# Dense FFN down projection rewritten as three float32r products with hi/lo operand splits, w2 slabs reshaped, and the layer-1 sum of squares made to follow the residual update tile by tile

A Trainium2 kernel in raw Bass, reviewed for correctness before it was run.

## The reference

~~~python
import math
import jax, jax.numpy as jnp
from jax import lax
import numpy as np
D_MODEL = 1024
BATCH = 1
SEQ = 256
DEPTH = 2
GRID_W = 64
CTX_LEN = 256
Q_BLOCK = 128
ROPE_THETA = 10000.0
NORM_EPS = 1e-6
MLA_HEADS = 8
MLA_Q_LORA = 384
MLA_KV_LORA = 256
MLA_NOPE = 64
MLA_ROPE = 32
MLA_V = 64
MLA_SCALE = (MLA_NOPE + MLA_ROPE) ** -0.5
GQA_HEADS = 8
GQA_KV_HEADS = 2
GQA_GROUP = GQA_HEADS // GQA_KV_HEADS
GQA_HEAD_DIM = 64
GQA_SCALE = GQA_HEAD_DIM ** -0.5
FFN_DENSE = 2816
N_EXPERTS = 8
TOP_K = 2
FFN_EXPERT = 3584
N_DENSE = (DEPTH + 1) // 2
N_MOE = DEPTH // 2
IN_SIZES = (MLA_Q_LORA, MLA_KV_LORA, MLA_ROPE,
            GQA_HEADS * GQA_HEAD_DIM, GQA_KV_HEADS * GQA_HEAD_DIM, GQA_KV_HEADS * GQA_HEAD_DIM,
            D_MODEL, D_MODEL)
D_IN = sum(IN_SIZES)
kernel_name = 'hybrid_mla_gqa_moe_prefix_ctx_trunk'
def rms_norm(x, g):
    xf = x.astype(jnp.float32)
    y = xf * lax.rsqrt(jnp.mean(xf * xf, axis=-1, keepdims=True) + NORM_EPS)
    return (y * g.astype(jnp.float32)).astype(x.dtype)
def modulate(h, shift, scale):
    return h * (1 + scale) + shift
def split_cols(y, sizes):
    offs, s = [], 0
    for n in sizes[:-1]:
        s += n
        offs.append(s)
    return jnp.split(y, offs, axis=-1)
def axial_rope_tables(n_ctx, n_lat, dim):
    half = dim // 2
    inv = ROPE_THETA ** (-(jnp.arange(half // 2, dtype=jnp.float32) * 2.0) / half)
    rows = n_lat // GRID_W
    t = jnp.arange(rows * GRID_W)
    row = (t // GRID_W).astype(jnp.float32)
    col = (t % GRID_W).astype(jnp.float32)
    zeros = jnp.zeros((n_ctx, half // 2), jnp.float32)
    ang_r = jnp.concatenate([zeros, row[:, None] * inv], axis=0)[:, None, :]
    ang_c = jnp.concatenate([zeros, col[:, None] * inv], axis=0)[:, None, :]
    return (jnp.cos(ang_r), jnp.sin(ang_r), jnp.cos(ang_c), jnp.sin(ang_c))
def _rotate(xa, cos, sin):
    x1, x2 = jnp.split(xa, 2, axis=-1)
    cos = cos.astype(xa.dtype)
    sin = sin.astype(xa.dtype)
    return jnp.concatenate([x1 * cos - x2 * sin, x1 * sin + x2 * cos], axis=-1)
def rope_2d(x, tabs):
    cos_r, sin_r, cos_c, sin_c = tabs
    half = x.shape[-1] // 2
    return jnp.concatenate([_rotate(x[..., :half], cos_r, sin_r),
                            _rotate(x[..., half:], cos_c, sin_c)], axis=-1)
def attn_blocks(q, k, v, scale):
    b, s, kh, g, dk = q.shape
    nb = s // Q_BLOCK
    qb = jnp.moveaxis(q.reshape(b, nb, Q_BLOCK, kh, g, dk), 1, 0)
    def one_block(q_blk):
        logits = jnp.einsum('bqhgd,bkhd->bhgqk', q_blk, k,
                            preferred_element_type=jnp.float32) * scale
        p = jax.nn.softmax(logits, axis=-1).astype(v.dtype)
        return jnp.einsum('bhgqk,bkhe->bqhge', p, v)
    out = lax.map(one_block, qb)
    return jnp.moveaxis(out, 0, 1).reshape(b, s, kh * g, v.shape[-1])
def attend(q, k, v, n_ctx, latent_only, scale):
    lat = attn_blocks(q[:, n_ctx:], k, v, scale)
    if latent_only:
        return lat
    ctx_out = attn_blocks(q[:, :n_ctx], k[:, :n_ctx], v[:, :n_ctx], scale)
    return jnp.concatenate([ctx_out, lat], axis=1)
def token_mixer(h, n_ctx, latent_only, w_in, q_norm_g, w_qb, kv_norm_g, w_kvb,
                gqa_q_g, gqa_k_g, w_o_mla, w_o_gqa, w_out, tabs_mla, tabs_gqa):
    b, t, _ = h.shape
    q_c, kv_c, k_pe, q_g, k_g, v_g, gate_mla, gate_gqa = split_cols(h @ w_in, IN_SIZES)
    q = (rms_norm(q_c, q_norm_g) @ w_qb).reshape(b, t, MLA_HEADS, MLA_NOPE + MLA_ROPE)
    q = jnp.concatenate([q[..., :MLA_NOPE], rope_2d(q[..., MLA_NOPE:], tabs_mla)], axis=-1)
    kv = (rms_norm(kv_c, kv_norm_g) @ w_kvb).reshape(b, t, MLA_HEADS, MLA_NOPE + MLA_V)
    k_pe = rope_2d(k_pe[:, :, None, :], tabs_mla)
    k = jnp.concatenate([kv[..., :MLA_NOPE],
                         jnp.broadcast_to(k_pe, (b, t, MLA_HEADS, MLA_ROPE))], axis=-1)
    v = kv[..., MLA_NOPE:]
    qg = rope_2d(rms_norm(q_g.reshape(b, t, GQA_HEADS, GQA_HEAD_DIM), gqa_q_g), tabs_gqa)
    qg = qg.reshape(b, t, GQA_KV_HEADS, GQA_GROUP, GQA_HEAD_DIM)
    kg = rope_2d(rms_norm(k_g.reshape(b, t, GQA_KV_HEADS, GQA_HEAD_DIM), gqa_k_g), tabs_gqa)
    vg = v_g.reshape(b, t, GQA_KV_HEADS, GQA_HEAD_DIM)
    start = n_ctx if latent_only else 0
    t_out = t - start
    o_mla = attend(q[:, :, :, None, :], k, v, n_ctx, latent_only, MLA_SCALE)
    o_mla = o_mla.reshape(b, t_out, MLA_HEADS * MLA_V) @ w_o_mla
    o_gqa = attend(qg, kg, vg, n_ctx, latent_only, GQA_SCALE)
    o_gqa = o_gqa.reshape(b, t_out, GQA_HEADS * GQA_HEAD_DIM) @ w_o_gqa
    merged = (jax.nn.sigmoid(gate_mla[:, start:]) * o_mla
              + jax.nn.sigmoid(gate_gqa[:, start:]) * o_gqa)
    return merged @ w_out
def swiglu(h, w1, w3, w2):
    return (jax.nn.silu(h @ w1) * (h @ w3)) @ w2
def moe_swiglu(h, router, w1, w3, w2):
    logits = (h @ router).astype(jnp.float32)
    top_val, top_idx = lax.top_k(logits, TOP_K)
    top_w = jax.nn.softmax(top_val, axis=-1)
    combine = jnp.sum(jax.nn.one_hot(top_idx, N_EXPERTS, dtype=jnp.float32) * top_w[..., None],
                      axis=-2).astype(h.dtype)
    y = jnp.zeros_like(h)
    for e in range(N_EXPERTS):
        y = y + combine[..., e:e + 1] * swiglu(h, w1[e], w3[e], w2[e])
    return y
def setup_inputs(seed: int = 0) -> dict:
    key = jax.random.key(seed)
    k = jax.random.split(key, 32)
    f32 = jnp.float32
    def w(i, shape, fan_in, s=1.0):
        return jax.random.normal(k[i], shape, f32) * (s * fan_in ** -0.5)
    def gain(i, shape):
        return 1.0 + 0.1 * jax.random.normal(k[i], shape, f32)
    D = D_MODEL
    return {
        'x': jax.random.normal(k[0], (BATCH, SEQ, D), f32),
        'c': jax.random.normal(k[1], (BATCH, D), f32),
        'ctx': jax.random.normal(k[2], (BATCH, CTX_LEN, D), f32),
        'c_ctx': jax.random.normal(k[3], (D,), f32),
        'w_ada': w(4, (DEPTH, D, 6 * D), D, 0.5),
        'b_ada': 0.1 * jax.random.normal(k[5], (DEPTH, 6 * D), f32),
        'norm1_g': gain(6, (DEPTH, D)),
        'norm2_g': gain(7, (DEPTH, D)),
        'w_in': w(8, (DEPTH, D, D_IN), D),
        'mla_q_norm_g': gain(9, (DEPTH, MLA_Q_LORA)),
        'mla_w_qb': w(10, (DEPTH, MLA_Q_LORA, MLA_HEADS * (MLA_NOPE + MLA_ROPE)), MLA_Q_LORA),
        'mla_kv_norm_g': gain(11, (DEPTH, MLA_KV_LORA)),
        'mla_w_kvb': w(12, (DEPTH, MLA_KV_LORA, MLA_HEADS * (MLA_NOPE + MLA_V)), MLA_KV_LORA),
        'gqa_q_norm_g': gain(13, (DEPTH, GQA_HEAD_DIM)),
        'gqa_k_norm_g': gain(14, (DEPTH, GQA_HEAD_DIM)),
        'w_o_mla': w(15, (DEPTH, MLA_HEADS * MLA_V, D), MLA_HEADS * MLA_V),
        'w_o_gqa': w(16, (DEPTH, GQA_HEADS * GQA_HEAD_DIM, D), GQA_HEADS * GQA_HEAD_DIM),
        'w_out': w(17, (DEPTH, D, D), D),
        'dense_w1': w(18, (N_DENSE, D, FFN_DENSE), D),
        'dense_w3': w(19, (N_DENSE, D, FFN_DENSE), D),
        'dense_w2': w(20, (N_DENSE, FFN_DENSE, D), FFN_DENSE),
        'moe_router': w(21, (N_MOE, D, N_EXPERTS), D),
        'moe_w1': w(22, (N_MOE, N_EXPERTS, D, FFN_EXPERT), D),
        'moe_w3': w(23, (N_MOE, N_EXPERTS, D, FFN_EXPERT), D),
        'moe_w2': w(24, (N_MOE, N_EXPERTS, FFN_EXPERT, D), FFN_EXPERT),
        'final_norm_g': gain(25, (D,)),
    }
def reference(x, c, ctx, c_ctx, w_ada, b_ada, norm1_g, norm2_g, w_in,
              mla_q_norm_g, mla_w_qb, mla_kv_norm_g, mla_w_kvb,
              gqa_q_norm_g, gqa_k_norm_g, w_o_mla, w_o_gqa, w_out,
              dense_w1, dense_w3, dense_w2, moe_router, moe_w1, moe_w3, moe_w2,
              final_norm_g):
    b, n_lat, d = x.shape
    n_ctx = ctx.shape[1]
    tabs_mla = axial_rope_tables(n_ctx, n_lat, MLA_ROPE)
    tabs_gqa = axial_rope_tables(n_ctx, n_lat, GQA_HEAD_DIM)
    silu_c = jax.nn.silu(c)
    silu_cc = jax.nn.silu(c_ctx)
    for l in range(DEPTH):
        last = l == DEPTH - 1
        mod_lat = (silu_c @ w_ada[l] + b_ada[l]).reshape(b, 1, 6, d)
        mod_ctx = (silu_cc @ w_ada[l] + b_ada[l]).reshape(1, 1, 6, d)
        sh1_l, sc1_l, g1_l, sh2_l, sc2_l, g2_l = [mod_lat[:, :, i] for i in range(6)]
        sh1_c, sc1_c, g1_c, sh2_c, sc2_c, g2_c = [mod_ctx[:, :, i] for i in range(6)]
        h = jnp.concatenate([modulate(rms_norm(ctx, norm1_g[l]), sh1_c, sc1_c),
                             modulate(rms_norm(x, norm1_g[l]), sh1_l, sc1_l)], axis=1)
        mix = token_mixer(h, n_ctx, last, w_in[l], mla_q_norm_g[l], mla_w_qb[l],
                          mla_kv_norm_g[l], mla_w_kvb[l], gqa_q_norm_g[l], gqa_k_norm_g[l],
                          w_o_mla[l], w_o_gqa[l], w_out[l], tabs_mla, tabs_gqa)
        x = x + g1_l * mix[:, -n_lat:]
        if not last:
            ctx = ctx + g1_c * mix[:, :n_ctx]
        h2_lat = modulate(rms_norm(x, norm2_g[l]), sh2_l, sc2_l)
        if last:
            h2 = h2_lat
        else:
            h2 = jnp.concatenate([modulate(rms_norm(ctx, norm2_g[l]), sh2_c, sc2_c), h2_lat], axis=1)
        if l % 2 == 0:
            f = swiglu(h2, dense_w1[l // 2], dense_w3[l // 2], dense_w2[l // 2])
        else:
            f = moe_swiglu(h2, moe_router[l // 2], moe_w1[l // 2], moe_w3[l // 2], moe_w2[l // 2])
        x = x + g2_l * f[:, -n_lat:]
        if not last:
            ctx = ctx + g2_c * f[:, :n_ctx]
    return rms_norm(x, final_norm_g)
_drawn_inputs = setup_inputs
def setup_inputs(seed=0):
    import zlib
    import numpy as np
    out = dict(_drawn_inputs(seed))
    spreads = {}
    factors = {'norm1_g': 5.36,
     'mla_q_norm_g': 8.0,
     'mla_kv_norm_g': 4.551,
     'gqa_q_norm_g': 8.0,
     'gqa_k_norm_g': 7.912}
    for name, (base, spread) in spreads.items():
        noise = np.random.default_rng([zlib.crc32(name.encode()), seed]).standard_normal(out[name].shape)
        drawn = base * np.exp(spread * noise) if base else spread * noise
        out[name] = __import__('jax').numpy.asarray(drawn.astype(out[name].dtype))
    for name, factor in factors.items():
        out[name] = (out[name] * factor).astype(out[name].dtype)
    return out
~~~

## The kernel before

This version passed the check below.

Parts that the change does not touch are left out, as marked.

~~~python
from contextlib import ExitStack
import numpy as np
import concourse.bass as bass
from concourse import mybir
F32 = mybir.dt.float32
F32R = mybir.dt.float32r
I32 = mybir.dt.int32
ALU = mybir.AluOpType
ACT = mybir.ActivationFunctionType
AX = mybir.AxisListType
P = 128
D = 1024
KD = D // P
LAT = 256
CTX = 256
TOK = CTX + LAT
NT = TOK // P
DEPTH = 2
EPS = 1e-6
QL, KVL, ROPE, NOPE, VD = 384, 256, 32, 64, 64
HM, HG, HKV, HD = 8, 8, 2, 64
DK = NOPE + ROPE
MLA_SCALE = DK ** -0.5
GQA_SCALE = HD ** -0.5
FFN = 2816
FT = FFN // P
NE = 8
FE = 3584
FET = FE // P
GRID_W = 64
THETA = 10000.0
C_Q, C_KV, C_PE, C_QG, C_KG, C_VG = 0, QL, QL + KVL, QL + KVL + ROPE, QL + KVL + ROPE + HG * HD, QL + KVL + ROPE + HG * HD + HKV * HD
C_GA = C_VG + HKV * HD
C_GB = C_GA + D
IN_SLABS = [(0, 192, True), (192, 192, True), (C_KV, KVL + ROPE, False), (C_KG, 2 * HKV * HD, False),
            (C_QG, 256, True), (C_QG + 256, 256, True)]
SLAB_KG = 3
ADA_PARTS, ADA_COLS = 3, 2048
RING = 6
SLOT = 2304
STEP_F = 512
STEPS = FE // STEP_F
G = 64
H = G // 2
GROUPS = [(H,), (G,), (P,), (P, H), (P, G), (P, G, G)]
MAXG = LAT // G
COUNT = 12
V_L = 64
V_CC, V_C, V_FIN, V_QN, V_KVN, V_GQ, V_GK = 128, 136, 144, 152, 158, 162, 164
V_ROWS = 166
# ... lines 51 to 54 left out
_UNITS = NT * (HM + HG)
LAYER_COUNTS = dict(
# ... lines 57 to 72 left out
def slab_list(a):
# ... lines 74 to 82 left out
    for l in range(DEPTH):
        for s, (c, n, _) in enumerate(IN_SLABS):
            add("in", cols(a["w_in"][l], c, n))
            if l == 0:
                for part, k in ada_in(s):
                    ada(0, part, k)
        add("qb", cols(a["mla_w_qb"][l], 0, HM * DK))
        add("kvb", cols(a["mla_w_kvb"][l], 0, HM * (NOPE + VD)))
        for jj in range(KD // 2):
            add("wo", cols(a["w_o_mla"][l], jj * 256, 256), cols(a["w_o_gqa"][l], jj * 256, 256))
            add("ga", cols(a["w_in"][l], C_GA + jj * 256, 256))
            add("gb", cols(a["w_in"][l], C_GB + jj * 256, 256))
        for s in range(4):
            add("out", cols(a["w_out"][l], s * 256, 256))
        if l == 0:
            for s in range(FT // 2):
                add("w1", cols(a["dense_w1"][0], s * 256, 256))
                add("w3", cols(a["dense_w3"][0], s * 256, 256))
                for part, k in ada_ffn(s):
                    ada(1, part, k)
            for h in range(2):
                for f in range(0, FT, 4):
                    n = min(4, FT - f)
                    add("w2", a["dense_w2"][0].rearrange("(f p) n -> p f n", p=P)[:, f:f + n, h * 512:h * 512 + 512])
    return out
def build(nc, a, out_dram):
    slabs = slab_list(a)
    n_slabs = len(slabs)
    with ExitStack() as ctx:
        def sb(name, shape, dt=F32):
            return ctx.enter_context(nc.sbuf_tensor(name, shape, dt))
        sems = {}
        def sem(name):
            if name not in sems:
                sems[name] = ctx.enter_context(nc.semaphore(name))
            return sems[name]
        def before_layer(name, l):
            return LAYER_COUNTS[name] if l else 0
        ring = [sb(f"ring{i}", [P, SLOT]) for i in range(RING)]
        x_res = sb("x_res", [P, NT, D])
        v_gqa = sb("v_gqa", [P, NT, HKV * HD])
        sizes = dict(R_mem=13312, hT_mem=KD * TOK, z_mem=NT * C_VG, q_mem=NT * HM * DK, v_mem=NT * HM * VD,
                     k_mem=NT * HM * DK)
        def layout(stack, tensors):
            return [stack.enter_context(nc.sbuf_tensor(name, shape, dt)) for name, shape, dt in tensors]
        with ExitStack() as stack:
            R_mem, hT_mem, z_mem, q_mem, v_mem, k_mem = layout(stack, [(n, [P, size], F32) for n, size in sizes.items()])
        with ExitStack() as stack:
            _, w_parts_12, hT_hi, hT_lo, w_parts_0 = layout(stack, [
                ("under_ffn", [P, sizes["R_mem"]], F32), ("w_parts_12", [P, 2, 2, KD, P], F32R),
                ("hT_hi", [P, KD, TOK], F32R), ("hT_lo", [P, KD, TOK], F32R),
                ("w_parts_0", [P, 1, 2, KD, P], F32R)])
        S_AT = 10240
        _, he_parts, _, e_parts, gTe_parts, _ = layout(ctx, [
            ("under_experts", [P, S_AT], F32), ("he_parts", [P, 2, KD, P], F32R),
            ("under_experts_2", [P, sizes["R_mem"] - S_AT - 2 * KD * P + sizes["hT_mem"]], F32),
            ("e_parts", [P, 3, 2, 2048], F32R),
            ("gTe_parts", [P, 2, 4, P], F32R),
            ("under_experts_3", [P, sum(sizes[n] for n in ("z_mem", "q_mem", "v_mem", "k_mem")) - 6 * 2048 - 8 * P], F32)])
        view = lambda mem, off, **dims: mem[:, off:off + int(np.prod(list(dims.values())))].rearrange(
            "p (" + " ".join(dims) + ") -> p " + " ".join(dims), **dims)
        v_mla = view(v_mem, 0, t=NT, c=HM * VD)
        hT = view(hT_mem, 0, k=KD, t=TOK)
        z = view(z_mem, 0, t=NT, c=C_VG)
        xn = view(z_mem, 0, t=NT, c=D)
        oT = view(z_mem, 0, j=KD, t=TOK)
        q_tm = view(q_mem, 0, t=NT, c=HM * DK)
        o_tm = view(q_mem, 0, b=2, c=2 * HM * VD)
        sig = view(q_mem, 0, b=4, c=TOK)
        mg_t = view(q_mem, 4 * TOK, b=2, c=TOK)
        k_tm = view(k_mem, 0, t=NT, c=HM * DK)
        probs = view(k_mem, 0, b=2, c=TOK)
        probsT = view(k_mem, 2 * TOK, b=2, c=TOK)
        add_t = view(k_mem, 0, c=512)
        silu_t = view(k_mem, 512, b=2, c=TOK)
        qT = view(R_mem, 0, h=HM, t=TOK)
        kT = view(R_mem, 4096, h=HM, t=TOK)
# ... lines 160 to 168 left out
        SPAN = 2 * LAT + LAT
# ... lines 170 to 173 left out
        CT = view(hT_mem, 0, g=MAXG, t=LAT)
# ... lines 175 to 224 left out
        ps = ctx.enter_context(nc.psum_tensor("ps", [P, 8, 512], F32))
# ... lines 226 to 234 left out
        def by_count(eng, count, body, lo=0, hi=len(GROUPS) - 1):
# ... lines 236 to 239 left out
            with eng.If(count < sum(GROUPS[mid]) + 1):
                by_count(eng, count, body, lo, mid)
            with eng.Else():
                by_count(eng, count, body, mid + 1, hi)
        class Groups:
# ... lines 245 to 248 left out
                self.inc = COUNT // self.n
                self.starts = [sum(widths[:g]) for g in range(self.n)]
                banks = [1 if w == G else 2 for w in widths]
                self.bank = [sum(banks[:g]) for g in range(self.n)]
                self.banks = sum(banks)
        HI_STEP, LO_STEP = RING, RING + 1
        HI_EXPERT, LO_EXPERT = 1 + STEPS * HI_STEP, 1 + STEPS * LO_STEP
        UP_BANK, TURN_BANK = (0, 7, 0), (6, 7, 6)
        ff_slab = {n: [i for i, (name, _) in enumerate(slabs) if name == n] for n in ("w1", "w3")}
        def ff_weights(n):
            f, m = divmod(n, 2)
            i = ff_slab[("w1", "w3")[m]][f // 2]
            w = ring[i % RING][:, 0:KD * 256].rearrange("p (k n) -> p k n", k=KD)[:, :, tk(f % 2)]
            parts = w_parts_0[:, 0] if n % 3 == 0 else w_parts_12[:, n % 3 - 1]
            return i, w, parts[:, 0], parts[:, 1]
        block = ctx.enter_context(nc.Block())
        @block.sync
        def _(sp):
            for i, (name, parts) in enumerate(slabs):
                if i >= RING:
                    sp.wait_ge(slab_used, i - RING + 1)
                off = 0
                for src in parts:
                    _, k, n = src.shape
                    dst = ring[i % RING][:, off:off + k * n].rearrange("p (k n) -> p k n", k=k)
                    sp.dma_start(dst, src).then_inc(loaded[i % RING], 16)
                    off += k * n
            w1 = a["moe_w1"][0].rearrange("e (k p) n -> p (e k) n", p=P)
            w3 = a["moe_w3"][0].rearrange("e (k p) n -> p (e k) n", p=P)
            w2 = a["moe_w2"][0].rearrange("e (f p) n -> p (e f) n", p=P)
            with sp.Fori(0, NE) as e:
                with sp.Fori(0, STEPS) as s:
                    for j in range(RING):
                        slot = (n_slabs + j) % RING
                        sp.wait_ge(slab_used, (e * STEPS + s) * RING + (n_slabs + j - RING + 1))
                        if j < 4:
                            src = (w1, w3)[j // 2][:, bass.ds(e * KD + 4 * (j % 2), 4), bass.ds(s * STEP_F, STEP_F)]
# ... lines 286 to 288 left out
                        dst = ring[slot][:, 0:2048].rearrange("p (k n) -> p k n", k=k)
                        sp.dma_start(dst, src).then_inc(loaded[slot], 16)
            for t in range(2):
                sp.wait_ge(sem("out_ready"), t + 1)
# ... lines 293 to 326 left out
        CONSTS = 8
        @block.tensor
        def _(pe):
            at = [0]
            spent = [0]
            def release(mm):
                if spent[0]:
                    mm.then_inc(slab_used, spent[0])
                    spent[0] = 0
            def slab():
                i = at[0]
                at[0] += 1
                pe.wait_ge(loaded[i % RING], load_count[i])
                views, o = [], 0
                for src in slabs[i][1]:
# ... lines 342 to 345 left out
            def ada(l, part, k, bank):
# ... lines 347 to 356 left out
                if k == KD - 1:
# ... lines 358 to 363 left out
                    mm.then_inc(sem("adaT_psum"), 1)
            def h_transpose(l, which, tiles):
                pe.wait_ge(sem(f"xn_ready{which}"), before_layer(f"xn_ready{which}", l) + len(tiles))
                for k in range(KD):
                    if k >= 4:
                        pe.wait_ge(sem(f"ht_taken{which}_{k % 2}"), before_layer(f"ht_taken{which}_{k % 2}", l) + (k - 4) // 2 + 1)
                    for t in tiles:
                        mm = pe.transpose(ps[:, k % 4, tk(t)], xn[:, t, tk(k)], ident[:, :])
                        if t != tiles[-1]:
                            release(mm)
                    mm.then_inc(sem(f"ht_psum{which}"), 1)
                for par in range(2):
                    pe.wait_ge(sem(f"ht_taken{which}_{par}"), before_layer(f"ht_taken{which}_{par}", l) + KD // 2)
            def rows(l, col, banks, name):
                for b, (c, kk) in zip(banks, [(c, kk) for c in col for kk in range(2)]):
# ... lines 379 to 400 left out
            for l in range(DEPTH):
# ... lines 402 to 568 left out
                if l == 0:
                    for s in range(FT // 2):
                        slab(), slab()
                        for j in range(2):
                            f = 2 * s + j
                            b = 2 * (f % 2)
                            if f >= 2:
                                pe.wait_ge(sem("gT_ready"), f - 1)
                            for m in range(2):
                                _, _, w_hi, w_lo = ff_weights(2 * f + m)
                                pe.wait_ge(sem("w_split"), 2 * f + m + 1)
                                for k in range(KD):
                                    if f == 0 and m == 0:
                                        pe.wait_ge(sem("h_split"), k + 1)
                                    mm = pe.matmul(ps[:, b + m, :], w_hi[:, k, :], hT_hi[:, k, :], start=(k == 0), stop=False)
                                    if k == 0:
                                        release(mm)
                                    pe.matmul(ps[:, b + m, :], w_hi[:, k, :], hT_lo[:, k, :], start=False, stop=False)
                                    mm = pe.matmul(ps[:, b + m, :], w_lo[:, k, :], hT_hi[:, k, :],
                                                   start=False, stop=(k == KD - 1))
                                mm.then_inc(sem("ff_psum"), 1)
                        spent[0] += 2
                        if s == 0:
                            pe.wait_ge(sem("g2_ready"), 4)
                        for part, k in ada_ffn(s):
                            ada(1, part, k, 6)
                    pe.wait_ge(sem("gT_ready"), FT)
                    pe.wait_ge(sem("mod_ready"), 2 * ADA_PARTS)
                    for h in range(2):
                        b = 4 if h == 0 else 0
                        for f0 in range(0, FT, 4):
                            w = slab()
                            for f in range(f0, min(f0 + 4, FT)):
                                for t in range(NT):
                                    mm = pe.matmul(ps[:, b + t, :], gT[:, f, tk(t)], w[:, f - f0, :],
                                                   start=(f == 0), stop=(f == FT - 1))
                                    if t == 0:
                                        release(mm)
                            spent[0] += 1
                        mm.then_inc(sem("dn_psum"), 1)
            pe.wait_ge(sem("router_loaded"), 16)
            for t in range(2):
                for k in range(KD):
                    mm = pe.matmul(ps[:, 0, t * NE:(t + 1) * NE], hT[:, k, tk(2 + t)], router[:, k, :],
                                   start=(k == 0), stop=(k == KD - 1))
                    release(mm) if k == 0 else None
            mm.then_inc(sem("lg_psum"), 1)
            pe.wait_ge(sem("sel_ready"), 1)
            pe.matmul(ps[:, 3, 0:NE], before[:, :], sel[:, 0, 0:NE], start=True, stop=True)
            pe.matmul(ps[:, 3, NE:2 * NE], ones[:, :], sel[:, 0, 0:NE], start=True, stop=False)
            pe.matmul(ps[:, 3, NE:2 * NE], before[:, :], sel[:, 1, 0:NE], start=False, stop=True)
            pe.matmul(ps[:, 3, 2 * NE:3 * NE], ones[:, :], sel[:, 0, 0:NE], start=True, stop=False)
            pe.matmul(ps[:, 3, 2 * NE:3 * NE], ones[:, :], sel[:, 1, 0:NE], start=False, stop=True)\
              .then_inc(sem("pos_psum"), 1)
            pe.wait_ge(sem("g2_ready"), 8)
            pe.wait_ge(sem("S_ready"), 1)
            for k in range(KD):
                if k >= 4:
                    pe.wait_ge(sem(("hAll_a", "hAll_v")[k % 2]), (k - 4) // 2 + 1)
                for t in range(2):
                    mm = pe.matmul(ps[:, 4 + k % 4, :], xn[:, 2 + t, tk(k)], S_all[:, t, :], start=(t == 0), stop=(t == 1))
                mm.then_inc(sem("hAll_psum"), 1)
            pe.wait_ge(sem("hAll_a"), KD // 2)
# ... lines 632 to 635 left out
            def expert(e, gr):
# ... lines 637 to 641 left out
                if not gr.split:
                    mm.then_inc(sem("e_parts_used"), STEPS * RING)
                with pe.Fori(0, STEPS) as s:
                    it = pe.snap(e * STEPS + s)
                    lo_base = pe.snap(e * LO_EXPERT + s * LO_STEP)
                    def arrived(j):
                        slot = (n_slabs + j) % RING
                        pe.wait_ge(loaded[slot], it * 16 + (tally[slot] + 16))
                    def split_products(j, outs):
                        pe.wait_ge(sem("e_split"), lo_base + (1 + j + (1 if j < 4 else 2)))
# ... lines 652 to 742 left out
                for t in range(2):
                    for half in range(2):
                        out = ps[:, (6, 0)[t] + half, :]
                        for g, width in enumerate(gr.widths):
                            rows_g = slice(G * half, G * half + G) if width == G else slice(0, P)
                            b = gr.bank[g] + (0 if width == G else half)
                            mm = pe.matmul(out, CT[rows_g, g, tk(t)], y[rows_g, b, :], start=(g == 0), stop=(g == ng - 1))
                    mm.then_inc(sem("sc_psum"), 1)
                pe.wait_ge(sem("acc_added"), e * 4 + 4)
            with pe.Fori(0, NE) as e:
                count = pe.value_load(cnt[0:1, bass.ds(e, 1)], min_val=0, max_val=LAT)
                pe.wait_ge(sem("hTe_ready"), e + 1)
                by_count(pe, count, lambda gr: expert(e, gr))
            rows(0, [lambda k: colv(V_FIN + k)], range(1, 3), "fin")
        @block.scalar
        def _(act):
            act.dma_start(vec_rows[:, 0, :], a["vecs"][0:P, :]).then_inc(sem("vec_loaded_a"), 16)
            act.dma_start(vec_rows[0:V_ROWS - P, 1, :], a["vecs"][P:V_ROWS, :]).then_inc(sem("vec_loaded_b"), 16)
            act.dma_start(x_res[:, 0:2, :], a["ctx"][0].rearrange("(t p) d -> p t d", p=P)).then_inc(sem("ctx_loaded"), 16)
            act.dma_start(x_res[:, 2:4, :], a["x"][0].rearrange("(t p) d -> p t d", p=P)).then_inc(sem("x_loaded"), 16)
            act.dma_start(rope[:, :, :], a["rope"].rearrange("(t p) d -> p t d", p=P)).then_inc(sem("rope_loaded"), 16)
            act.dma_start(router[:, :, :], a["moe_router"][0].rearrange("(k p) n -> p k n", p=P))\
               .then_inc(sem("router_loaded"), 16)
            def squares(l, which, tiles):
                for i, t in enumerate(tiles):
                    act.activation(xn[:, t, :], x_res[:, t, :], ACT.Square, accum_out=ss[:, i:i + 1])\
                       .then_inc(sem(f"ss_ready{which}"), 1)
                act.wait_ge(sem(f"ms_ready{which}"), before_layer(f"ms_ready{which}", l) + 1)
                act.activation(rs[:, 0:len(tiles)], ss[:, 0:len(tiles)], ACT.Sqrt).then_inc(sem(f"rms_ready{which}"), 1)
            def modulate(l, which, tiles, A, sh):
                for k in range(0, KD, 2):
                    act.wait_ge(sem(f"ht_psum{which}"), before_layer(f"ht_psum{which}", l) + k + 1)
                    for c in ((0, 1) if 0 in tiles else (1,)):
                        ins = act.activation(hT[:, k, c * CTX:(c + 1) * CTX], ps[:, k % 4, c * CTX:(c + 1) * CTX],
                                             ACT.Identity, scale=A[:, l, k, c:c + 1], bias=mod[:, l, sh + k, c:c + 1])
                    ins.then_inc(sem(f"ht_taken{which}_0"), 1)
            def rows(l, n, bank0, name, dst):
                for b in range(n):
                    act.wait_ge(sem(f"{name}_psum"), 4 * l + b + 1)
                    act.activation(dst(b), ps[:, bank0 + b, :], ACT.Copy).then_inc(sem(f"{name}_ready"), 1)
            n_sq = [0]
            act.wait_ge(sem("vec_done"), 1)
            act.wait_ge(sem("const_ready"), CONSTS)
            act.activation(sc32[:, :, 0:2], vec[:, V_CC:V_CC + 16].rearrange("p (c k) -> p k c", c=2), ACT.Silu)\
               .then_inc(sem("vec_ready"), 1)
            act.wait_ge(sem("ctx_loaded"), 16)
            act.wait_ge(sem("x_loaded"), 16)
            for l in range(DEPTH):
                tq = tiles_q(l)
                nq = len(tq) * P
                if l > 0:
                    act.wait_ge(sem("dn_added"), 2)
                squares(l, 1, range(NT))
                act.wait_ge(sem("mod_ready"), ADA_PARTS * l + 1)
                modulate(l, 1, range(NT), A1, 0)
                n = -1
                for s, (c, cols, q) in enumerate(IN_SLABS):
                    for t in (tq if q else range(NT)):
                        n += 1
                        act.wait_ge(sem("in_psum"), before_layer("in_psum", l) + n + 1)
                        if s == SLAB_KG:
                            act.activation(v_gqa[:, t, :], ps[:, 4 + n % 3, P:2 * P], ACT.Copy)
                            cols = P
                        act.activation(z[:, t, c:c + cols], ps[:, 4 + n % 3, 0:cols], ACT.Copy)\
                           .then_inc(sem("z_ready"), 1)
                    if s == 2:
                        act.wait_ge(sem("z_ready"), before_layer("z_ready", l) + n + 1)
                        for t in tq:
# ... lines 811 to 830 left out
                for t in range(NT):
                    for h in range(2):
# ... lines 833 to 837 left out
                        act.activation(v_mla[:, t, h * 256:h * 256 + 256].rearrange("p (h c) -> p h c", h=4),
                                       src[:, :, NOPE:NOPE + VD], ACT.Copy).then_inc(sem("up_taken"), 1)
                for m in range(HG + HKV):
                    act.wait_ge(sem("gT_psum"), before_layer("gT_psum", l) + m + 1)
# ... lines 842 to 844 left out
                    else:
                        act.activation(kgT[0:HD, m - HG, :], ps[0:HD, m % 4, :], ACT.Copy).then_inc(sem("gT_taken"), 1)
                for h in range(HM):
                    act.wait_ge(sem("qkT_psum"), before_layer("qkT_psum", l) + 2 * h + 1)
# ... lines 849 to 879 left out
                if l == 0:
                    def weights_hi(n):
                        i, w, w_hi, _ = ff_weights(n)
                        act.wait_ge(loaded[i % RING], load_count[i])
                        if n in (1, 2):
                            act.wait_ge(sem("h_split"), KD)
                        act.activation(w_hi, w, ACT.Copy).then_inc(sem("w_hi_ready"), 1)
                    act.wait_ge(sem("ht_psum2"), KD)
                    weights_hi(0)
                    for k in range(KD):
                        act.wait_ge(sem(f"ht_taken2_{k % 2}"), k // 2 + 1)
                        act.activation(hT_hi[:, k, :], hT[:, k, :], ACT.Copy).then_inc(sem("h_hi_ready"), 1)
                    weights_hi(1)
                    weights_hi(2)
                    for f in range(FT):
                        act.wait_ge(sem("ff_psum"), 2 * f + 1)
                        if f >= 2:
                            act.wait_ge(sem("gT_ready"), f - 1)
                        act.activation(silu_t[:, f % 2, :], ps[:, 2 * (f % 2), :], ACT.Silu).then_inc(sem("silu_ready"), 1)
                        for m in range(2):
                            if 2 * f + m + 3 < 2 * FT:
                                act.wait_ge(sem("ff_psum"), 2 * f + m + 1)
                                weights_hi(2 * f + m + 3)
            act.wait_ge(sem("lgm_ready"), 1)
            act.activation(ex[:, :, :], ex[:, :, :], ACT.Exp).then_inc(sem("ex_ready"), 1)
            act.wait_ge(sem("mod_ready"), 2 * ADA_PARTS)
            for k in range(0, KD, 2):
                act.wait_ge(sem("hAll_psum"), k + 1)
                act.activation(hAll[:, k, 0:2 * LAT], ps[:, 4 + k % 4, :], ACT.Identity, scale=A2[:, 1, k, 1:2],
                               bias=mod[:, 1, 24 + k, 1:2]).then_inc(sem("hAll_a"), 1)
            act.activation(silu_junk[:, 0:1], nmax[:, 0:1], ACT.Silu).then_inc(sem("silu_table"), 1)
            act.wait_ge(sem("silu_table"), 1)
            def expert_groups(e, gr):
                inc = gr.inc
                if gr.split:
                    act.wait_ge(sem("hTe_ready"), e + 1)
                    act.activation(he_parts[:, 0, :, :], hTe[:, :, 0:P], ACT.Copy).then_inc(sem("e_hi_ready"), 1)
                else:
                    act.activation(nmax[:, 0:1], rsum[:, 0:1], ACT.Copy).then_inc(sem("e_hi_ready"), HI_EXPERT)
                with act.Fori(0, STEPS) as s:
                    it = act.snap(e * STEPS + s)
                    def slab_hi(j):
                        slot = (n_slabs + j) % RING
                        act.wait_ge(loaded[slot], it * 16 + (tally[slot] + 16))
                        act.wait_ge(sem("e_parts_used"), it * RING + (j + 1))
                        act.activation(e_parts[:, j % 3, 0, :], ring[slot][:, 0:2048], ACT.Copy)\
                           .then_inc(sem("e_hi_ready"), 1)
# ... lines 927 to 941 left out
                    for g in range(gr.n):
# ... lines 943 to 947 left out
                        act.activation(into, ps[:, TURN_BANK[g], 0:4 * width].rearrange("p (i s) -> p i s", i=4),
                                       ACT.Copy).then_inc(sem("gTe_ready"), inc)
            with act.Fori(0, NE) as e:
                count = act.value_load(cnt[0:1, bass.ds(e, 1)], min_val=0, max_val=LAT)
                by_count(act, count, lambda gr: expert_groups(e, gr))
                act.wait_ge(sem("y_psum"), e + 1)
                for g in (0, 1):
                    act.activation(y[:, g, :], ps[:, 2 + g, :], ACT.Copy).then_inc(sem("y_ready_a"), 1)
                act.wait_ge(sem("CT_psum"), e * 2 + 1)
                act.activation(CT[:, 0:2, :], ps[:, 0, :].rearrange("p (g t) -> p g t", g=2), ACT.Copy)\
# ... lines 958 to 966 left out
        def _(dve):
# ... lines 968 to 972 left out
            def bc(ap, shape):
                return ap.to_broadcast(shape)
            def norm(l, which, tiles):
                n = len(tiles)
                dve.wait_ge(sem(f"ss_ready{which}"), before_layer(f"ss_ready{which}", l) + n)
                dve.tensor_scalar(ss[:, 0:n], ss[:, 0:n], 1.0 / D, EPS, ALU.mult, ALU.add)\
                   .then_inc(sem(f"ms_ready{which}"), 1)
                dve.wait_ge(sem(f"rms_ready{which}"), before_layer(f"rms_ready{which}", l) + 1)
                then(dve.reciprocal(rs[:, 0:n], rs[:, 0:n]))
                for i, t in enumerate(tiles):
                    dve.tensor_scalar(xn[:, t, :], x_res[:, t, :], rs[:, i:i + 1], None, ALU.mult)\
                       .then_inc(sem(f"xn_ready{which}"), 1)
            def ada(l, part, bank):
                n = ADA_PARTS * l + part
# ... lines 987 to 1002 left out
                last.then_inc(sem("mod_ready"), 1)
            def modulate(l, which, tiles, A, sh):
                dve.wait_ge(sem("mod_ready"), ADA_PARTS * l + (1 if which == 1 else 3))
                for k in range(1, KD, 2):
                    dve.wait_ge(sem(f"ht_psum{which}"), before_layer(f"ht_psum{which}", l) + k + 1)
                    for c in ((0, 1) if 0 in tiles else (1,)):
                        ins = dve.tensor_scalar(hT[:, k, c * CTX:(c + 1) * CTX], ps[:, k % 4, c * CTX:(c + 1) * CTX],
                                                A[:, l, k, c:c + 1], mod[:, l, sh + k, c:c + 1], ALU.mult, ALU.add)
                    ins.then_inc(sem(f"ht_taken{which}_1"), 1)
            def rotate(xs, t, heads, dim, stride, tab, ta, tb):
                f = dim // 4
# ... lines 1014 to 1032 left out
            for l in range(DEPTH):
# ... lines 1034 to 1108 left out
                for i in range(n_units + 3):
# ... lines 1110 to 1121 left out
                    if 0 <= j < n_units:
# ... lines 1123 to 1127 left out
                        dve.tensor_scalar(o_tm[:, qi % 2, h * VD:(h + 1) * VD], ps[:, 5 + j % 2, 0:VD],
                                          rinv[:, j % 4:j % 4 + 1], None, ALU.mult).then_inc(sem("o_ready"), 1)
                for j in range(KD):
                    dve.wait_ge(sem("sig_ready"), before_layer("sig_ready", l) + j + 1)
# ... lines 1132 to 1139 left out
                for s in range(4):
                    for t in tq:
# ... lines 1142 to 1145 left out
                        dve.tensor_tensor(x_res[:, t, s * 256:s * 256 + 256], x_res[:, t, s * 256:s * 256 + 256],
                                          add_t[:, 0:256], ALU.add).then_inc(sem("x1_added"), 1)
                        dve.wait_ge(sem("x1_added"), before_layer("x1_added", l) + n + 1)
                norm(l, 2, tq)
                modulate(l, 2, tq, A2, 24)
                if l == 0:
                    def weights_lo(n):
                        _, w, w_hi, w_lo = ff_weights(n)
                        dve.wait_ge(sem("w_hi_ready"), n + 1)
                        dve.tensor_tensor(w_lo, w, w_hi, ALU.subtract).then_inc(sem("w_split"), 1)
                    weights_lo(0)
                    for k in range(KD):
                        dve.wait_ge(sem("h_hi_ready"), k + 1)
                        dve.tensor_tensor(hT_lo[:, k, :], hT[:, k, :], hT_hi[:, k, :], ALU.subtract)\
                           .then_inc(sem("h_split"), 1)
                    weights_lo(1)
                    weights_lo(2)
                    for f in range(FT):
                        if 2 * f + 3 < 2 * FT:
                            weights_lo(2 * f + 3)
                        dve.wait_ge(sem("silu_ready"), f + 1)
                        dve.wait_ge(sem("ff_psum"), 2 * f + 2)
                        dve.tensor_tensor(gT[:, f, :], silu_t[:, f % 2, :], ps[:, 2 * (f % 2) + 1, :], ALU.mult)\
                           .then_inc(sem("gT_ready"), 1)
                        if 2 * f + 4 < 2 * FT:
                            weights_lo(2 * f + 4)
                        if f % 2:
                            for part, k in ada_ffn(f // 2):
                                if k == KD - 1:
                                    ada(1, part, 6)
                    for h in range(2):
                        dve.wait_ge(sem("dn_psum"), h + 1)
                        for t in range(NT):
                            then(dve.tensor_tensor(add_t[:, :], gate_row[:, t // 2, h * 512:h * 512 + 512],
                                                   ps[:, (4 if h == 0 else 0) + t, :], ALU.mult))
                            ins = dve.tensor_tensor(x_res[:, t, h * 512:h * 512 + 512], x_res[:, t, h * 512:h * 512 + 512],
                                                    add_t[:, :], ALU.add)
                            if t < NT - 1:
                                then(ins)
                        ins.then_inc(sem("dn_added"), 1)
                        dve.wait_ge(sem("dn_added"), h + 1)
            dve.wait_ge(sem("lg_psum"), 1)
            then(dve.tensor_copy(lg[:, :, :], ps[:, 0, 0:2 * NE].rearrange("p (t e) -> p t e", t=2)))
            then(dve.tensor_reduce(v1[:, :], lg[:, :, :], AX.X, ALU.max))
            dve.tensor_tensor(ex[:, :, :], lg[:, :, :], bc(v1[:, :].unsqueeze(2), [P, 2, NE]), ALU.subtract)\
               .then_inc(sem("lgm_ready"), 1)
            for t in range(2):
                a3 = cmp_a[:, t, :].rearrange("p (e j) -> p e j", e=NE)
                b3 = cmp_b[:, t, :].rearrange("p (e j) -> p e j", e=NE)
                other = bc(lg[:, t, :].unsqueeze(1), [P, NE, NE])
                own = bc(lg[:, t, :].unsqueeze(2), [P, NE, NE])
                dve.tensor_tensor(a3, other, own, ALU.is_gt)
                then(dve.tensor_tensor(b3, other, own, ALU.is_equal))
                then(dve.tensor_tensor(b3, b3, lower[:, :, :], ALU.mult))
                then(dve.tensor_tensor(a3, a3, b3, ALU.add))
                then(dve.tensor_reduce(rank[:, t, :], a3, AX.X, ALU.add))
            dve.tensor_scalar(sel[:, :, 0:NE], rank[:, :, :], 1.5, None, ALU.is_lt).then_inc(sem("sel_ready"), 1)
            dve.wait_ge(sem("sel_ready"), 1)
            dve.wait_ge(sem("ex_ready"), 1)
# ... lines 1205 to 1235 left out
            def hidden(e, gr):
# ... lines 1237 to 1249 left out
                with dve.Fori(0, STEPS) as s:
                    it = dve.snap(e * STEPS + s)
                    hi_base = dve.snap(e * HI_EXPERT + s * HI_STEP)
                    def slab_lo(j):
                        dve.wait_ge(sem("e_hi_ready"), hi_base + (1 + j + 1))
                        dve.tensor_tensor(e_parts[:, j % 3, 1, :], ring[(n_slabs + j) % RING][:, 0:2048],
                                          e_parts[:, j % 3, 0, :], ALU.subtract).then_inc(sem("e_split"), 1)
                    if gr.split:
                        for j in range(5):
                            slab_lo(j)
                    for g in range(gr.n):
                        dve.wait_ge(sem("silu_e_ready"), it * COUNT + inc * (g + 1))
                        if gr.widths[g] == P:
                            dve.tensor_tensor(h_w[:, :], h_w[:, :], ps[:, 1, :], ALU.mult).then_inc(sem("he_ready"), inc)
                            dve.wait_ge(sem("gTe_ready"), it * COUNT + inc)
                            dve.tensor_tensor(gTe_parts[:, 1, :, :], ps[:, TURN_BANK[g], :].rearrange("p (i s) -> p i s", i=4),
                                              gTe_parts[:, 0, :, :], ALU.subtract).then_inc(sem("e_split"), 1)
                            slab_lo(5)
                        else:
# ... lines 1269 to 1288 left out
            for t in range(2):
                dve.tensor_tensor(x_res[:, 2 + t, :], x_res[:, 2 + t, :], acc[:, t, :], ALU.add).then_inc(sem("xf_ready"), 1)
            dve.wait_ge(sem("ssf_ready"), 2)
            dve.tensor_scalar(ss[:, 0:2], ss[:, 0:2], 1.0 / D, EPS, ALU.mult, ALU.add).then_inc(sem("msf_ready"), 1)
# ... lines 1293 to 1299 left out
_WEIGHTS = ["w_ada", "w_in", "mla_w_qb", "mla_w_kvb", "w_o_mla", "w_o_gqa", "w_out", "dense_w1", "dense_w3", "dense_w2",
# ... lines 1301 to 1319 left out
def kernel(**inputs):
# ... lines 1321 to 1328 left out
    for n, v in given.items():
        arrays[f"in_{n}"] = v
        aps[n] = nc.dram_tensor(f"in_{n}", v.shape, mybir.dt.from_np(v.dtype), kind="ExternalInput").ap()
    out = nc.dram_tensor("out", (1, LAT, D), F32, kind="ExternalOutput").ap()
# ... lines 1333 to 1336 left out
~~~

## The change

The down projection of the dense FFN replaces full fp32 matmuls with a compensated float32r form. ScalarE rounds each w2 row block and each `gT` block to a high part, VectorE subtracts to get the low part, and TensorE adds hi·hi, hi·lo and lo·hi into eight PSUM banks, one per token tile and column half. The parts are double-buffered in `dn_w` and `dn_g`, laid over memory that the up projection has finished with, and each w2 slab now carries two full-width row blocks. As the last block finishes tile by tile, the residual update and the next layer's squares start on the tiles that are already complete.

~~~diff
--- before.py
+++ after.py
@@ -99,12 +99,10 @@
                 add("w1", cols(a["dense_w1"][0], s * 256, 256))
                 add("w3", cols(a["dense_w3"][0], s * 256, 256))
                 for part, k in ada_ffn(s):
                     ada(1, part, k)
-            for h in range(2):
-                for f in range(0, FT, 4):
-                    n = min(4, FT - f)
-                    add("w2", a["dense_w2"][0].rearrange("(f p) n -> p f n", p=P)[:, f:f + n, h * 512:h * 512 + 512])
+            for f in range(0, FT, 2):
+                add("w2", a["dense_w2"][0].rearrange("(f p) n -> p f n", p=P)[:, f:f + 2, :])
     return out
 def build(nc, a, out_dram):
     slabs = slab_list(a)
     n_slabs = len(slabs)
@@ -131,8 +129,12 @@
             _, w_parts_12, hT_hi, hT_lo, w_parts_0 = layout(stack, [
                 ("under_ffn", [P, sizes["R_mem"]], F32), ("w_parts_12", [P, 2, 2, KD, P], F32R),
                 ("hT_hi", [P, KD, TOK], F32R), ("hT_lo", [P, KD, TOK], F32R),
                 ("w_parts_0", [P, 1, 2, KD, P], F32R)])
+        with ExitStack() as stack:
+            _, dn_w, dn_g = layout(stack, [
+                ("under_down", [P, sizes["R_mem"]], F32), ("dn_w", [P, 2, 2, D], F32R),
+                ("dn_g", [P, 2, 2, TOK], F32R)])
         S_AT = 10240
         _, he_parts, _, e_parts, gTe_parts, _ = layout(ctx, [
             ("under_experts", [P, S_AT], F32), ("he_parts", [P, 2, KD, P], F32R),
             ("under_experts_2", [P, sizes["R_mem"] - S_AT - 2 * KD * P + sizes["hT_mem"]], F32),
@@ -260,8 +262,11 @@
             i = ff_slab[("w1", "w3")[m]][f // 2]
             w = ring[i % RING][:, 0:KD * 256].rearrange("p (k n) -> p k n", k=KD)[:, :, tk(f % 2)]
             parts = w_parts_0[:, 0] if n % 3 == 0 else w_parts_12[:, n % 3 - 1]
             return i, w, parts[:, 0], parts[:, 1]
+        def dn_weights(f):
+            i = [i for i, (name, _) in enumerate(slabs) if name == "w2"][f // 2]
+            return i, ring[i % RING][:, f % 2 * D:f % 2 * D + D]
         block = ctx.enter_context(nc.Block())
         @block.sync
         def _(sp):
             for i, (name, parts) in enumerate(slabs):
@@ -593,20 +598,28 @@
                         for part, k in ada_ffn(s):
                             ada(1, part, k, 6)
                     pe.wait_ge(sem("gT_ready"), FT)
                     pe.wait_ge(sem("mod_ready"), 2 * ADA_PARTS)
-                    for h in range(2):
-                        b = 4 if h == 0 else 0
-                        for f0 in range(0, FT, 4):
-                            w = slab()
-                            for f in range(f0, min(f0 + 4, FT)):
-                                for t in range(NT):
-                                    mm = pe.matmul(ps[:, b + t, :], gT[:, f, tk(t)], w[:, f - f0, :],
-                                                   start=(f == 0), stop=(f == FT - 1))
-                                    if t == 0:
+                    for f in range(FT):
+                        if f % 2 == 0:
+                            slab()
+                        pe.wait_ge(sem("dn_split"), 2 * f + 2)
+                        for t in range(NT):
+                            for h in range(2):
+                                n = 0
+                                for g, w in ((0, 0), (0, 1), (1, 0)):
+                                    mm = pe.matmul(ps[:, 2 * t + h, :], dn_g[:, f % 2, g, tk(t)],
+                                                   dn_w[:, f % 2, w, h * 512:h * 512 + 512],
+                                                   start=(f == 0 and n == 0), stop=(f == FT - 1 and n == 2))
+                                    n += 1
+                                    if t == 0 and h == 0 and n == 1:
                                         release(mm)
+                                if f == FT - 1:
+                                    mm.then_inc(sem("dn_psum"), 1)
+                        if f < FT - 1:
+                            mm.then_inc(sem("dn_used"), 1)
+                        if f % 2 == 1:
                             spent[0] += 1
-                        mm.then_inc(sem("dn_psum"), 1)
             pe.wait_ge(sem("router_loaded"), 16)
             for t in range(2):
                 for k in range(KD):
                     mm = pe.matmul(ps[:, 0, t * NE:(t + 1) * NE], hT[:, k, tk(2 + t)], router[:, k, :],
@@ -762,10 +775,12 @@
             act.dma_start(x_res[:, 2:4, :], a["x"][0].rearrange("(t p) d -> p t d", p=P)).then_inc(sem("x_loaded"), 16)
             act.dma_start(rope[:, :, :], a["rope"].rearrange("(t p) d -> p t d", p=P)).then_inc(sem("rope_loaded"), 16)
             act.dma_start(router[:, :, :], a["moe_router"][0].rearrange("(k p) n -> p k n", p=P))\
                .then_inc(sem("router_loaded"), 16)
-            def squares(l, which, tiles):
+            def squares(l, which, tiles, added=None):
                 for i, t in enumerate(tiles):
+                    if added:
+                        act.wait_ge(sem(added), 2 * (i + 1))
                     act.activation(xn[:, t, :], x_res[:, t, :], ACT.Square, accum_out=ss[:, i:i + 1])\
                        .then_inc(sem(f"ss_ready{which}"), 1)
                 act.wait_ge(sem(f"ms_ready{which}"), before_layer(f"ms_ready{which}", l) + 1)
                 act.activation(rs[:, 0:len(tiles)], ss[:, 0:len(tiles)], ACT.Sqrt).then_inc(sem(f"rms_ready{which}"), 1)
@@ -789,11 +804,9 @@
             act.wait_ge(sem("x_loaded"), 16)
             for l in range(DEPTH):
                 tq = tiles_q(l)
                 nq = len(tq) * P
-                if l > 0:
-                    act.wait_ge(sem("dn_added"), 2)
-                squares(l, 1, range(NT))
+                squares(l, 1, range(NT), added="dn_added" if l else None)
                 act.wait_ge(sem("mod_ready"), ADA_PARTS * l + 1)
                 modulate(l, 1, range(NT), A1, 0)
                 n = -1
                 for s, (c, cols, q) in enumerate(IN_SLABS):
@@ -899,8 +912,17 @@
                         for m in range(2):
                             if 2 * f + m + 3 < 2 * FT:
                                 act.wait_ge(sem("ff_psum"), 2 * f + m + 1)
                                 weights_hi(2 * f + m + 3)
+                    act.wait_ge(sem("ff_psum"), 2 * FT)
+                    for f in range(FT):
+                        if f >= 2:
+                            act.wait_ge(sem("dn_used"), f - 1)
+                        i, w = dn_weights(f)
+                        act.wait_ge(loaded[i % RING], load_count[i])
+                        act.activation(dn_w[:, f % 2, 0, :], w, ACT.Copy).then_inc(sem("dn_hi_ready"), 1)
+                        act.wait_ge(sem("gT_ready"), f + 1)
+                        act.activation(dn_g[:, f % 2, 0, :], gT[:, f, :], ACT.Copy).then_inc(sem("dn_hi_ready"), 1)
             act.wait_ge(sem("lgm_ready"), 1)
             act.activation(ex[:, :, :], ex[:, :, :], ACT.Exp).then_inc(sem("ex_ready"), 1)
             act.wait_ge(sem("mod_ready"), 2 * ADA_PARTS)
             for k in range(0, KD, 2):
@@ -1172,19 +1194,24 @@
                         if f % 2:
                             for part, k in ada_ffn(f // 2):
                                 if k == KD - 1:
                                     ada(1, part, 6)
-                    for h in range(2):
-                        dve.wait_ge(sem("dn_psum"), h + 1)
-                        for t in range(NT):
+                    for f in range(FT):
+                        _, w = dn_weights(f)
+                        dve.wait_ge(sem("dn_hi_ready"), 2 * f + 1)
+                        dve.tensor_tensor(dn_w[:, f % 2, 1, :], w, dn_w[:, f % 2, 0, :], ALU.subtract)\
+                           .then_inc(sem("dn_split"), 1)
+                        dve.wait_ge(sem("dn_hi_ready"), 2 * f + 2)
+                        dve.tensor_tensor(dn_g[:, f % 2, 1, :], gT[:, f, :], dn_g[:, f % 2, 0, :], ALU.subtract)\
+                           .then_inc(sem("dn_split"), 1)
+                    for t in range(NT):
+                        for h in range(2):
+                            dve.wait_ge(sem("dn_psum"), 2 * t + h + 1)
                             then(dve.tensor_tensor(add_t[:, :], gate_row[:, t // 2, h * 512:h * 512 + 512],
-                                                   ps[:, (4 if h == 0 else 0) + t, :], ALU.mult))
-                            ins = dve.tensor_tensor(x_res[:, t, h * 512:h * 512 + 512], x_res[:, t, h * 512:h * 512 + 512],
-                                                    add_t[:, :], ALU.add)
-                            if t < NT - 1:
-                                then(ins)
-                        ins.then_inc(sem("dn_added"), 1)
-                        dve.wait_ge(sem("dn_added"), h + 1)
+                                                   ps[:, 2 * t + h, :], ALU.mult))
+                            dve.tensor_tensor(x_res[:, t, h * 512:h * 512 + 512], x_res[:, t, h * 512:h * 512 + 512],
+                                              add_t[:, :], ALU.add).then_inc(sem("dn_added"), 1)
+                            dve.wait_ge(sem("dn_added"), 2 * t + h + 1)
             dve.wait_ge(sem("lg_psum"), 1)
             then(dve.tensor_copy(lg[:, :, :], ps[:, 0, 0:2 * NE].rearrange("p (t e) -> p t e", t=2)))
             then(dve.tensor_reduce(v1[:, :], lg[:, :, :], AX.X, ALU.max))
             dve.tensor_tensor(ex[:, :, :], lg[:, :, :], bc(v1[:, :].unsqueeze(2), [P, 2, NE]), ALU.subtract)\
~~~

## The check

The check is the build for the chip, then a run in the instruction-level simulator with its race detector on. The run must end, and the outputs must be finite and agree with the reference within bounds. The ways it can end:

A. it passes
B. a data race: two accesses to the same memory (SBUF, PSUM or DRAM) that nothing orders, a PSUM bank conflict among them
C. a semaphore race: a wait that different increments can meet, or an increment or clear that is not ordered with a wait and can change what the wait sees
D. deadlock or hang: instructions wait on each other for ever, whether the build finds the cycle, the simulator stops, or the run times out
E. NaN or inf turns up in an output or on the way
F. wrong values: finite, but they differ from the reference by more than the check allows
G. a read of memory that was never written or still holds another tile's data, or an access out of bounds
H. the build refuses the kernel: no space, an operand or instruction that the hardware rules do not allow, or a check of the builder such as low-precision accumulation
I. the chip stops the program with an error

## The review, before the run

**Addresses.** The `dn_*` stack starts where `R_mem` starts. After 13312 columns, `dn_w` (2·2·1024 = 4096) covers `hT_mem` exactly, which is also `w_parts_12`. `dn_g` (2·2·512 = 2048) covers `z_mem[0:2048]`, the first half of `hT_hi`. `xn = view(z_mem, 0, t=NT, c=D)` starts at the same column. So `xn[:, 0, :]` is slot 0 of `dn_g`, and `xn[:, 1, :]` is slot 1 (hi at 1024–1535, lo at 1536–2047).

**Entry into the buffers.** ScalarE waits `ff_psum >= 2 * FT` = 44, so every up-projection matmul has read `w_parts` and `hT_hi`. The `w_split` and `h_split` writes come before those matmuls. Safe.

**Double buffering.** For block f, ScalarE waits `dn_used >= f - 1`, which means blocks 0 to f-2 are finished. VectorE follows through `dn_hi_ready`, and TensorE through `dn_split >= 2f + 2`. `dn_used` reaches 21 and the largest wait is 20. `dn_split` and `dn_hi_ready` both reach 44. Safe.

**`gT`.** ScalarE waits `gT_ready >= f + 1`. VectorE's own later read is ordered through `dn_hi_ready`. Safe.

**Ring.** There are 11 w2 slabs of 2048 columns in a 2304-column slot, and `f % 2 * D` matches the `p (k n)` layout. ScalarE and VectorE now read the slot, but `dn_split` puts both reads before the matmuls of that block, and `slab_used` rises on a later matmul. `spent` grows 11 times, and the last unit goes out with the router matmul. `n_slabs` drops by one, and the visible expert code takes its slots from `n_slabs`. The loader runs several slabs ahead, so no cycle shows.

**PSUM.** Banks 0–3 are free after `gT_ready >= FT`, and 6–7 after `mod_ready`. Each bank holds one group, started at `f == 0 and n == 0`. VectorE reads bank 2t+h only after `dn_psum >= 2t + h + 1`. Layer-1 transposes wait for `xn_ready1`, which follows all eight reads. Safe.

**Numerics and dtypes.** The three products use the same scheme as the up projection, with the same operand types. Only lo·lo is dropped.

**Exit from the buffers: least trust.** The old code waited for all of the down projection before `squares(1, 1, ...)`. Now tile i waits `dn_added >= 2 * (i + 1)`. That orders `x_res`, but the Square also writes its full output into `xn[:, t, :]`.

- i = 0 writes `z_mem[0:1024]`, slot 0, last read by block 20. `dn_added >= 2` implies that block 21 has finished tile 0, so block 20 is done. Safe.
- i = 1 writes `z_mem[1024:2048]`, slot 1. Block 21 (`f % 2 == 1`) reads that slot for every t. `dn_added >= 4` follows from `dn_psum >= 4`, which proves only tiles 0 and 1. TensorE still has 12 matmuls for tiles 2 and 3, reading `dn_g[:, 1, g, tk(t)]` at columns 1280–1535 and 1792–2047. Every one of those columns lies inside the write.
- i = 2 and 3 write columns 2048–4095, old `hT_hi`, which is free.

For i = 1 no other wait stands between. ScalarE's last `dn_used` wait was for 20, and block 21 does not increment `dn_used` at all. VectorE's two passes per half may run slower than three float32r matmuls, so TensorE may well have finished by then and the values may be right. That is timing, not an order: the engines synchronise only through semaphores, as the Trainium skill's "Trainium Architecture — The Big Picture" says. A detector that follows semaphore edges should report the ScalarE write against the TensorE read. If tiles 2 and 3 do run late, they take squared residuals as their stationary operand.

The remaining doubt is whether the detector needs a real overlap in time, and what the unseen code holds.

A 0.13, B 0.78, C 0.02, D 0.02, E 0.01, F 0.02, G 0.01, H 0.01, I 0.00

Forecast: B

## The result

The version failed with a data race.

~~~text
RaceCondition: Single-core race (core 0)
WRITE(z_mem) without proper synchronization with prior op READ(dn_g) which is PE instruction #3051, but this WRITE is only synchronized with PE instructions through #3046.
Prior Instruction I-4154 :  PE Matmult out=[dt.float32@ps_set+2560:[[4096, 128], [1, 512]]] in=[dt.float32r@dn_w_set+3584:[[4096, 128], [1, 512]], dt.float32r@dn_g_set+1280:[[2048, 128], [1, 128]]] start_tensor_calc=False stop_tensor_calc=False tile_size=(128, 128) tile_position=(0, 0) 
Current Instruction I-7226 : ACT Activation wait:S[dn_added]>=4 out=[dt.float32@z_mem_set+1024:[[5248, 128], [1, 1024]], dt.float32@ss_set+1:[[8, 128], [1, 1]]] in=[dt.float32@x_res_set+1024:[[4096, 128], [1, 1024]], 0, 1, 0] func=ActivationFunctionType.Square  update:S[ss_ready1]++1
~~~

## The repair

A later version passed the same check. Against the failing version:

~~~diff
--- before.py
+++ after.py
@@ -125,21 +125,21 @@
             return [stack.enter_context(nc.sbuf_tensor(name, shape, dt)) for name, shape, dt in tensors]
         with ExitStack() as stack:
             R_mem, hT_mem, z_mem, q_mem, v_mem, k_mem = layout(stack, [(n, [P, size], F32) for n, size in sizes.items()])
         with ExitStack() as stack:
             _, w_parts_12, hT_hi, hT_lo, w_parts_0 = layout(stack, [
                 ("under_ffn", [P, sizes["R_mem"]], F32), ("w_parts_12", [P, 2, 2, KD, P], F32R),
                 ("hT_hi", [P, KD, TOK], F32R), ("hT_lo", [P, KD, TOK], F32R),
                 ("w_parts_0", [P, 1, 2, KD, P], F32R)])
         with ExitStack() as stack:
-            _, dn_w, dn_g = layout(stack, [
+            _, dn_w, _, dn_g = layout(stack, [
                 ("under_down", [P, sizes["R_mem"]], F32), ("dn_w", [P, 2, 2, D], F32R),
-                ("dn_g", [P, 2, 2, TOK], F32R)])
+                ("under_down_2", [P, NT * D], F32), ("dn_g", [P, 2, 2, TOK], F32R)])
         S_AT = 10240
         _, he_parts, _, e_parts, gTe_parts, _ = layout(ctx, [
             ("under_experts", [P, S_AT], F32), ("he_parts", [P, 2, KD, P], F32R),
             ("under_experts_2", [P, sizes["R_mem"] - S_AT - 2 * KD * P + sizes["hT_mem"]], F32),
             ("e_parts", [P, 3, 2, 2048], F32R),
             ("gTe_parts", [P, 2, 4, P], F32R),
             ("under_experts_3", [P, sum(sizes[n] for n in ("z_mem", "q_mem", "v_mem", "k_mem")) - 6 * 2048 - 8 * P], F32)])
         view = lambda mem, off, **dims: mem[:, off:off + int(np.prod(list(dims.values())))].rearrange(
             "p (" + " ".join(dims) + ") -> p " + " ".join(dims), **dims)
~~~

## Why

**The fault.** Two parts of the change meet in the same bytes. The new layout puts `dn_g` straight after `dn_w`, at column 13312 + 4096 = 17408 from the start of `R_mem`. `z_mem` starts there too (13312 + KD * TOK). `xn = view(z_mem, 0, t=NT, c=D)` therefore has `xn[:, 1, :]` on columns 1024–2047 of `z_mem`, which are slot 1 of `dn_g`.

The other part is the early start of the squares. `act.wait_ge(sem(added), 2 * (i + 1))` lets tile 1 go at `dn_added >= 4`. The activation writes its full output to `xn[:, t, :]` as well as the sum to `ss`.

**What that wait proves.** VectorE's fourth `dn_added` follows `dve.wait_ge(sem("dn_psum"), 2 * t + h + 1)` with t = 1, h = 1, so `dn_psum >= 4`. TensorE increments `dn_psum` only at `f == FT - 1`, once per (t, h). Block 21 has therefore finished tiles 0 and 1 and nothing more is known. Its 12 matmuls for tiles 2 and 3 follow, and each reads slot 1 because 21 % 2 = 1.

**The message fits by count.** Take #3046 as the matmul with the fourth `dn_psum`. Next come three matmuls for t = 2, h = 0, then those for t = 2, h = 1. The fifth, #3051, is the pair (g, w) = (0, 1).

- Its output at `ps_set+2560` is bank 5, which is 2·2 + 1.
- Its `dn_w_set+3584` is slot 1, low part, half 1 (2048 + 1024 + 512).
- Its `dn_g_set+1280` is slot 1, high part, tile 2 (1024 + 256).

The ScalarE instruction waits `S[dn_added]>=4` and writes `z_mem_set+1024` for 1024 columns, with `ss_set+1`. That is i = 1.

The other tiles are clear. Tile 0 lands on slot 0, last read by block 20, which precedes block 21 on TensorE. Tiles 2 and 3 write columns 2048–4095, outside `dn_g` there.

**The repair.** `("under_down_2", [P, NT * D], F32)` inserts 4096 columns before `dn_g`, and the extra `_` in the unpacking accounts for it. `dn_g` now starts at column 4096 of `z_mem`, just past the last column of `xn`. It takes the final 1152 columns of `z_mem` (its size is 5248) and the first 896 of `q_mem`.

Square and matmul no longer share a byte, so this is a cure. The early start of the squares is kept.

On entry the new place is sound by the lines shown. It is the first half of the old `hT_lo`, whose matmuls are covered by `act.wait_ge(sem("ff_psum"), 2 * FT)`. The layer-1 writes to `z` that are shown wait for `in_psum`, which comes from later TensorE work. Of the layer-1 writers through the views of `q_mem` only the `o_tm` write is shown, and its waits, like the other writers through these views, are in lines left out; there the passing run is the evidence.

No other line differs, so the rest of the change passed as it stood. Another repair would be to wait for `dn_added >= 8` before tile 1's Square (not run).

**Not settled.** The evidence does not say why #3051 is named and not #3047, which reads the same columns. It does not say whether the two accesses overlapped in simulated time, or whether any value came out wrong.

## On a chip

A real hazard on a chip: the Trainium skill's "Trainium Architecture — The Big Picture" says the engines run in parallel and synchronise only through semaphores, and no semaphore orders this pair. If the Square landed first, block 21's products for tiles 2 and 3, the latent rows, would take squared residuals as their stationary operand and the output would be wrong without an error. Whether TensorE would in practice finish first is a question of timing that nothing shown decides.

## The review in hindsight

The review forecast B and named the write and a group of twelve reads that holds the one the tool reported. The deciding step was to treat the Square's full output as a write, "but the Square also writes its full output into `xn[:, t, :]`", and to lay each `xn` tile over the slots of `dn_g`. It then asked how far the wait reaches: "`dn_adde​d >= 4` follows from `dn_psum >= 4`, which proves only tiles 0 and 1". The tool's read at `dn_g_set+1280` lies in the columns it gave, 1280–1535.

Its doubt whether the detector needs an actual overlap in time remains open.

One detail is wrong, with no effect on the forecast: "the last unit goes out with the router matmul". The down projection sits inside `if l == 0:`, so layer 1 runs before the router. `h_transpose` calls `release(mm)`, so the last `slab_used` unit goes out early in layer 1.

## What to carry to other kernels

When a wait for a whole stage is split into waits per tile, list every operand that the released instruction writes, the elementwise output beside an accumulator output included, and check each against the buffers that the unfinished tiles still read or write. Of the matmuls, a semaphore on finished outputs proves only those up to that increment; an operand buffer shared by all tiles stays in use until the last one. Where buffers are laid over each other, work out the column ranges in numbers before letting a consumer start early.
